# A change to a kernel

A Trainium2 kernel in raw Bass. Each change is traced through the code before it is run; then its result is given, and at the end why.

## The inputs

From the reference program:

~~~python
D_MODEL = 1024
BATCH = 1
SEQ = 512
DEPTH = 2
MEM_LEN = 256
D_FF = 2816
CONV_CH = 256
CONV_W = 31
SC_CH = 256
SC_W = 3
N_HEADS = 8
HEAD_DIM = 64
ATT_W = N_HEADS * HEAD_DIM
IDX_HEADS = 4
IDX_DIM = 64
TOPK_MAX = 256
Q_BLOCK = 128
ROPE_THETA = 10000.0
XA_HEADS = 4
XA_DIM = D_MODEL // XA_HEADS
MIX_W = CONV_CH + SC_CH + ATT_W
SPLIT_SIZES = (CONV_CH, CONV_CH,
               SC_CH, SC_CH, SC_CH,
               ATT_W, ATT_W, ATT_W,
               IDX_HEADS * IDX_DIM, IDX_DIM, IDX_HEADS)
N_IN = sum(SPLIT_SIZES)
SPLIT_POINTS = tuple(int(v) for v in np.cumsum(SPLIT_SIZES)[:-1])
IDX_SCALE = (IDX_HEADS ** -0.5) * (IDX_DIM ** -0.5)
RET_HEADS = 4
RET_QK_DIM = 64
RET_V_DIM = 128
RET_CHUNK = 128
DIFF_HEADS = 4
DIFF_HEAD_DIM = 64
DIFF_V_DIM = 2 * DIFF_HEAD_DIM
FFN_HIDDEN = ((int(math.ceil(8 * D_MODEL / 3)) + 255) // 256) * 256
NORM_EPS = 1e-6
RET_Q_W = RET_HEADS * RET_QK_DIM
RET_V_W = RET_HEADS * RET_V_DIM
DIFF_V_W = DIFF_HEADS * DIFF_V_DIM
def setup_inputs(seed=0):
    out = dict(first_inputs(seed))
    for name, value in second_inputs(seed + 1).items():
        if name != "x":
            out[name + "_2"] = value
    return out
def setup_inputs(seed=0):
    import zlib
    import numpy as np
    out = dict(_drawn_inputs(seed))
    spreads = {}
    factors = {'ffn1_norm': 3.291,
     'conf_ln_g': 4.903,
     'conf_ln_b': 4.841,
     'xa_norm': 8.0,
     'mem_norm': 8.0,
     'ffn2_norm': 5.337,
     'final_norm': 3.314,
     'ret_norm_2': 17.005,
     'diff_norm_2': 12.894,
     'ffn_norm_2': 2.979,
     'final_norm_2': 8.119}
    for name, (base, spread) in spreads.items():
        noise = np.random.default_rng([zlib.crc32(name.encode()), seed]).standard_normal(out[name].shape)
        drawn = base * np.exp(spread * noise) if base else spread * noise
        out[name] = __import__('jax').numpy.asarray(drawn.astype(out[name].dtype))
    for name, factor in factors.items():
        out[name] = (out[name] * factor).astype(out[name].dtype)
    return out
~~~

## The kernel

This version passes the check below. Parts that the changes do not touch are left out, as marked.

~~~python
import math
from contextlib import ExitStack, contextmanager
import numpy as np
import concourse.bass as bass
from concourse import mybir
F32 = mybir.dt.float32
F32R = mybir.dt.float32r
I32 = mybir.dt.int32
ACT = mybir.ActivationFunctionType
ALU = mybir.AluOpType
AX_X = mybir.AxisListType.X
P = 128
S = 512
D = 1024
F = 2816
KT = D // P
NQ = S // P
MEM = 256
RING = 4
CH = KT * P
BIG = 1e30
TAKEN = -3e38
EPS = 1e-6
LN_EPS = 1e-5
TAPS, SC_TAPS = 31, 3
TOPK = 128
ROUNDS = TOPK // 8
PAD, SC_PAD = TAPS - 1, SC_TAPS - 1
MADE, ADDED = 2 * TAPS, 2 * TAPS - 2
LOG_GAMMA = [math.log(1.0 - 2.0 ** (-5 - h)) for h in range(4)]
SLOPE = [2.0 ** (-8.0 * (h + 1) / 4) for h in range(4)]
LAM_INIT = [0.8 - 0.6 * math.exp(-0.3 * m) for m in range(2)]
TWO_PI = (6.28125, 0.0019350051879882812, 2 * math.pi - 6.28125 - 0.0019350051879882812)
ROUND = 1.5 * 2 ** 23
C_ID, C_ONE, C_ROT, C_DIST, C_NEG, C_DEC, C_BIG, C_INV = 0, 128, 256, 384, 896, 1408, 1920, 2048
C_N = C_INV + 1
G_FFN1, G_FINAL, G_MIX, G_XA, G_MEM, G_FFN2, G_ATTN2, G_FINAL2, G_FFNN2 = 0, 16, 24, 40, 56, 72, 88, 104, 112
G_DW, G_DWB = 128, 252
G_JOINT = 280
G_LNG, G_LNB, G_SC, G_RET, G_DIF = 256, 260, 264, 276, 278
G_N = 3 * P
IN1 = ([(3072, 68), (2816, 128), (2944, 128)]
       + [(128 * c, 128) for c in range(10)]
       + [(1280 + 128 * c, 128) for c in range(12)])
N_IN1 = len(IN1)
C_AV, C_AG, C_BG, C_CG, C_BH, C_Q, C_K, C_V = 3, 5, 7, 9, 11, 13, 17, 21
R_Q, R_K, R_V, R_G, D_Q, D_K, D_V = 0, 2, 4, 8, 12, 16, 20
NORM0 = R_G + 9
F_GROUPS = [(0, 8), (8, 8), (16, 6)]
F_TILES = F // P
N_FFN = 2 * F_TILES + KT * len(F_GROUPS)
O_MIX = N_FFN
O_OUT = O_MIX + len(IN1)
O_WQ = O_OUT + 8
O_KV = O_WQ + 8
O_WO = O_KV + 16
O_FFN2 = O_WO + 8
N_L1 = O_FFN2 + N_FFN
O2_OUT = 24
O2_FFN = O2_OUT + 8
N_L2 = O2_FFN + N_FFN
L1_AT = [0, N_L1]
L2_AT = [2 * N_L1, 2 * N_L1 + N_L2]
LAG = 3
ROPES, SCORES1, PV1 = 11, 48, 12
TAP_STEPS = range(7, 24)
def taps_at(c):
    n = len(TAP_STEPS)
    return range((c - TAP_STEPS[0]) * MADE // n, (c - TAP_STEPS[0] + 1) * MADE // n) if c in TAP_STEPS else range(0)
def rounds_before(p):
    return min(3 * ROUNDS, 3 * (p - 5) if p < 13 else 24 + 9 * (p - 13) // 4 if p < 21 else 42 + 2 * (p - 21))
WTILES = [0, 128, 384, 768]
def constants():
    c = np.zeros((P, C_N), np.float32)
    p = np.arange(P)[:, None]
    m = np.arange(S)[None, :]
    c[:, C_ID:C_ID + P] = np.eye(P)
    for j in range(P):
        c[j + 32 if j % 64 < 32 else j - 32, C_ROT + j] = -1.0 if j % 64 < 32 else 1.0
    dist = 384 + p - m
    c[:, C_DIST:C_DIST + S] = dist
    c[:, C_NEG:C_NEG + S] = np.where(dist >= 0, 0.0, -BIG)
    c[:, C_DEC:C_DEC + S] = np.where(m - p >= 0, m - p, 1e9)
    c[:, C_BIG:C_BIG + P] = np.where(np.arange(P)[None, :] <= p, 0.0, BIG)
    inv = (10000.0 ** (-np.arange(0, 64, 2) / 64)).astype(np.float32)
    c[:, C_INV] = inv[np.arange(P) % 32]
    c[:, C_ONE:C_ONE + P] = 1.0
    return c
class At:
    def __init__(self, base, i=0):
        self.base, self.i = base, i
        self.slot, self.no, self.turn = base % RING, base + 4 * i, base // RING + i
    def plus(self, c):
        return At(self.base + c, self.i)
class Chain:
    def __init__(self, sem):
        self.sem, self.base, self.k = sem, 0, 0
    def done(self, eng, ins):
        ins.then_inc(self.sem, 1)
        self.k += 1
        eng.wait_ge(self.sem, self.base + self.k)
    @contextmanager
    def loop(self, eng, start, end, per):
        base, k = self.base, self.k
        with eng.Fori(start, end) as i:
            self.base = base + (i - start) * per
            yield i
            assert self.k == k + per, f"per should be {self.k - k}"
        self.base, self.k = base, k + per * (end - start)
def two_blocks(nc, A, out):
    ctx = ExitStack()
    with ctx:
        def sb(name, shape, dt=F32):
            return ctx.enter_context(nc.sbuf_tensor(name, shape, dt))
        def sem(name):
            return ctx.enter_context(nc.semaphore(name))
# ... lines 117 to 124 left out
        mem = sb("mem", [P, 16140])
        with ExitStack() as operands:
            u_hi, u_lo, h_hi, h_lo = (
                operands.enter_context(nc.sbuf_tensor(n, [P, KT * S], F32R)) for n in ("u_hi", "u_lo", "h_hi", "h_lo"))
        spare = sb("spare", [P, 4 * KT * S])
        U_HI, U_LO, H_HI = 0, KT, 2 * KT
        bank = [ctx.enter_context(nc.psum_tensor(f"bank{i}", [P, S], F32)) for i in range(8)]
        def from_slot(n):
            return [bank[(n + i) % RING] for i in range(RING)] + bank[RING:]
        def view(at, n):
            return mem[:, at:at + n]
        def tile(t, k, n=1):
            if isinstance(k, int):
                return t[:, k * S:(k + n) * S]
            return t[:, bass.ds(k * S, n * S)]
        def col(k):
            return par[:, k:k + 1] if isinstance(k, int) else par[:, bass.ds(k, 1)]
        def f32(ap):
            return ap.bitcast(F32)
        ident, rot = const[:, C_ID:C_ID + P], const[:, C_ROT:C_ROT + P]
        ones = const[:, C_ONE:C_ONE + P]
        one = const[:, C_ONE:C_ONE + 1]
        y_buf = [view(13572, S), view(14084, S)]
        square, diag = y_buf
        rope_t = view(14596, S)
        sumsq = rope_t
        conv = [view(15108, S), view(15620, S)]
        gate_t, tanh_t, up_t = view(0, S), view(S, S), view(2 * S, S)
        sp = [tile(spare, U_HI + i) for i in range(4)]
        prob = [tile(spare, U_HI + 4 + i) for i in range(4)]
        px = [p_[:, 0:MEM] for p_ in prob]
        dsp = [[tile(spare, U_HI + 2 * b + i) for i in range(2)] for b in range(4)]
        dp = [[tile(spare, U_LO + 2 * b + i) for i in range(2)] for b in range(4)]
        q_t, k_t, v_t = view(0, 2048), view(2048, 2048), view(4096, 2048)
        work = [view(6144 + WTILES[t], P * (t + 1)) for t in range(NQ)]
        pt = [view(11520, 2048), view(7424, 2048)]
        q_idx = [view(7424 + S * h, S) for h in range(2)]
        a_pad = [view(9472 + (PAD + S) * i, PAD + S) for i in range(2)]
        k_idx = view(10556, S)
        yb_t = k_idx
        tap_t = [tile(spare, H_HI + 6 + i) for i in (0, 1, KT, KT + 1)]
        relu_t = [view(11520 + S * i, S) for i in range(2)]
        c_pad = [view(11520 + (SC_PAD + S) * i, SC_PAD + S) for i in range(2)]
        b_gate = [view(12548 + S * i, S) for i in range(2)]
        qx = view(0, 4096)
        km, vm = view(4096, 2048), view(6144, 2048)
        mem_in = view(8192, 2048)
        ptx = [view(10240 + 1024 * i, 1024) for i in range(2)]
        vx_t = [view(12800 + MEM * i, MEM) for i in range(2)]
        rq_t, rk_t, rv_t = view(0, 1024), view(1024, 1024), view(2048, 2048)
        dq_t, dk_t, dv_t = view(11264, 2048), view(2048, 2048), view(0, 2048)
        head_d = rope_t
        z_t = view(4096, 2048)
        table = [view(6144 + S * i, S) for i in range(2)]
        sd = view(7168, 2048)
        d_pt = [sd, view(9216, 2048)]
        gate_s = view(9216, 2048)
        zsq = conv
        x_in = view(0, 4096)
        par_in = view(8192, G_N)
        pos_i = view(9216, S).bitcast(I32)
        ang, turns, cos_half, x_sq = view(9728, S), view(10752, S), view(11264, S), view(11776, NQ * D)
        lam_in = view(10240, 2 * 4 * 64)
        y_out = tile(spare, U_HI, KT)
        z_in = view(2048, 4096)
        j_sq, j_sum = view(2048, 4096), view(6144, S)
        j_diag, j_scale = y_buf[0], view(11264, S)
        neg_max = [small[:, i:i + 1] for i in range(8)]
        row_sum = [small[:, 8 + i:9 + i] for i in range(8)]
        row_inv = [small[:, 16 + i:17 + i] for i in range(8)]
        var, inv = small[:, 24:28], small[:, 28:32]
        ln_var, ln_inv = small[:, 32:36], small[:, 36:40]
        w_idx = small[:, 40:56]
        max8 = small[:, 56:64]
        h_var, h_inv = small[:, 64:80], small[:, 80:96]
        minus_half = small[:, 96:112]
        neg_lam = small[:, 112:114]
        lam_s = small[:, 114:118]
# ... lines 203 to 205 left out
        D_BANK = ((4, 5), (0, 1))
        V_BANK = (7, 4)
        R_BANK = (6, 5)
        S_BANK, T_BANK = (4, 5, 3), (6, 7)
# ... lines 210 to 228 left out
        wi_tr, wi_set = sem("wi_tr"), sem("wi_set")
        idx_mm, idx_relu, idx_add = sem("idx_mm"), sem("idx_relu"), sem("idx_add")
        pads, a_tanh, a_glu = sem("pads"), sem("a_tanh"), sem("a_glu")
        tap_made, tap_added = sem("tap_made"), sem("tap_added")
# ... lines 233 to 245 left out
        chain_v, chain_a, chain_p = sem("chain_v"), sem("chain_a"), sem("chain_p")
        W = {n: A[n].rearrange("l (k p) n -> l p k n", p=P) for n in (
# ... lines 248 to 252 left out
            def load(p, w, l, k0, kn, c, width=P):
                sp_e.wait_ge(split, p.no + 1)
                dst = raw[:, p.slot, 0:kn * P].rearrange("p (k n) -> p k n", n=P)[:, :, 0:width]
                cols = slice(c, c + width) if isinstance(c, int) else bass.ds(c, width)
                sp_e.dma_start(dst, w[l, :, k0:k0 + kn, cols]).then_inc(raw_in[p.slot], 16)
            def load_ffn(n, l, gate, up, down, ahead=0):
                for f0, fn in F_GROUPS:
                    with sp_e.Fori(0 if f0 else ahead, fn // 2) as i:
                        for j in range(4):
                            load(At(n + j, i), W[up if j % 2 else gate], l, 0, KT, (i * 2 + (f0 + j // 2)) * P)
                    n = n + 2 * fn
                    with sp_e.Fori(0, 2) as i:
                        for j in range(4):
                            load(At(n + j, i), W[down], l, f0, fn, (i * 4 + j) * P)
                    n = n + 8
            def load_plain(n, l, name, chunks):
                with sp_e.Fori(0, chunks // 4) as i:
                    for j in range(4):
                        load(At(n + j, i), W[name], l, 0, KT, (i * 4 + j) * P)
# ... lines 272 to 322 left out
        def _(pe):
            mm = nc.tensor.matmul
            def chunk(p, rhs_hi, rhs_lo, kn=KT, last=None, n=S, ks=None):
# ... lines 326 to 330 left out
                for k in ks:
                    if last is not None and k >= kn - 2:
                        pe.wait_ge(last[0], last[1] - (kn - 1 - k))
                    w = slice(k * P, (k + 1) * P)
# ... lines 335 to 341 left out
            def stat(q):
                pe.wait_ge(sq_sum, 8 * q)
                for t in range(NQ):
                    ins = mm(bank[7][:, t:t + 1], sumsq[:, t * P:(t + 1) * P], one, start=True, stop=True)
                if q == 8:
                    for t in range(NQ):
                        ins = mm(bank[7][:, NQ + t:NQ + t + 1], j_sum[:, t * P:(t + 1) * P], one, start=True, stop=True)
                ins.then_inc(stat_mm, 1)
            def spread(q):
                pe.wait_ge(stat_diag, q + 1)
                mm(bank[7][:, :], ones, diag, start=True, stop=True).then_inc(stat_bc, 1)
            def first_two(p, q, j, **kw):
                last = (u_ready, 8 * q + 8)
                if j == 0:
                    pe.wait_ge(u_ready, 8 * q + 6)
                chunk(p, u_hi, u_lo, last=last if j == 0 else None)
                if j == (1 if q == 8 else 0) and q:
                    stat(q)
                if j == 1 and q and q != 8:
                    spread(q)
            def result_transpose(k):
                pe.wait_ge(z_rounded, k + 1)
                if k >= 2:
                    pe.wait_ge(x_set, 16 + k - 1)
                for t in range(NQ):
                    ins = nc.tensor.transpose(bank[4 + k % 2][:, t * P:(t + 1) * P], z_in[:, k * S + t * P:k * S + (t + 1) * P], ident)
                ins.then_inc(x_tr, 1)
            def ffn(n, q, f, end=False):
                for g, (f0, fn) in enumerate(F_GROUPS):
                    if g == 0:
                        if not q:
                            for k in range(KT):
                                pe.wait_ge(u_ready, k + 1)
                                chunk(At(n), u_hi, u_lo, ks=range(k, k + 1))
                        for j in range(0 if q else 1, 4):
                            first_two(At(n + j), q, j)
                            if not q and j == 1:
                                pe.wait_ge(par_in_set, 16 * 15)
                                for t in range(3):
                                    ins = nc.tensor.transpose(bank[6][:, t * P:(t + 1) * P], par_in[:, t * P:(t + 1) * P], ident)
                                ins.then_inc(par_tr, 1)
                            if not q and j == 2:
                                spread(0)
                    with pe.Fori(1 if g == 0 else 0, fn // 2) as i:
# ... lines 386 to 402 left out
            def plain(at, chunks, hi, lo, n=S, last=None):
                if last is not None:
                    pe.wait_ge(last[0], last[1] - 2)
                    for j in range(4):
                        chunk(At(at + j), hi, lo, n=n, last=last if j == 0 else None)
                with pe.Fori(0 if last is None else 1, chunks // 4) as i:
                    for j in range(4):
                        chunk(At(at + j, i), hi, lo, n=n)
            def rotate(r0, r, n, src, rows=P):
                pe.wait_ge(taken, n + RING + 1)
                if r >= 2:
                    pe.wait_ge(roped, r0 + r - 1)
                mm(bank[R_BANK[r % 2]][0:rows, :], rot[0:rows, 0:rows], src[0:rows, :], start=True, stop=True).then_inc(rot_mm, 1)
            def transposes(e, src, blocks, to, width=P):
                for j in range(blocks):
                    ins = nc.tensor.transpose(bank[to][:, j * P:(j + 1) * P], src[:, j * P:(j + 1) * P], ident)
                ins.then_inc(e, 1)
            def v_transpose(v0, i, n, c, blocks=NQ, src=None, banks=T_BANK):
                pe.wait_ge(taken, n + RING + 1)
                if i >= 2:
                    pe.wait_ge(v_set, v0 + i - 1)
                transposes(v_tr, src if src is not None else y_buf[c % 2], blocks, banks[c % 2])
            pe.wait_ge(first_in, 32)
            nc.tensor.transpose(bank[3][:, 0:2 * KT], par_in[0:2 * KT, 0:P], const[0:2 * KT, C_ID:C_ID + 2 * KT]).then_inc(par_tr, 1)
            for t in range(NQ):
                pe.wait_ge(x_landed[t], 16)
            for k in range(KT):
                if k >= 4:
                    pe.wait_ge(x_set, k - 3)
                for t in range(NQ):
                    ins = nc.tensor.transpose(bank[4 + k % 4][:, t * P:(t + 1) * P],
                                              x_in[:, t * D + k * P:t * D + (k + 1) * P], ident)
                ins.then_inc(x_tr, 1)
            for l in range(2):
                L = L1_AT[l]
                turned = from_slot(L + O_OUT)
                ffn(L, 4 * l, 2 * l)
                n0, q, r0 = L + O_MIX, 4 * l + 1, ROPES * l
                for c in range(N_IN1):
                    if c < 2:
                        first_two(At(n0 + c), q, c)
                    else:
                        chunk(At(n0 + c), u_hi, u_lo)
                    p = c - 1
                    if p == 0:
                        rotate(r0, 0, n0, y_buf[0], 64)
                        for t in range(NQ):
                            ins = nc.tensor.transpose(bank[7][:, 4 * t:4 * t + 4], y_buf[0][64:68, t * P:(t + 1) * P],
                                                      const[64:68, C_ID + 64:C_ID + 68])
                        ins.then_inc(wi_tr, 1)
                    if 1 <= p < 3:
                        rotate(r0, p, n0 + p, y_buf[p % 2])
                    if C_Q <= p < C_V:
                        rotate(r0, 3 + p - C_Q, n0 + p, y_buf[p % 2])
                    if p == 4:
                        pe.wait_ge(roped, r0 + 3)
                        pe.wait_ge(k_low, 16 * (l + 1))
                        for i in range(12):
                            t, h = 1 + i // 4, i % 4
                            rows = slice(64 * (h % 2), 64 * (h % 2) + 64)
                            if i >= 2:
                                pe.wait_ge(idx_relu, 12 * l + i - 1)
                            mm(bank[S_BANK[i % 2]][:, 0:P * (t + 1)], q_idx[h // 2][rows, t * P:(t + 1) * P],
                               k_idx[rows, 0:P * (t + 1)], start=True, stop=True).then_inc(idx_mm, 1)
                    if p >= C_V:
                        v_transpose(12 * l, p - C_V, n0 + p, p, banks=V_BANK)
                v_transpose(12 * l, 3, n0 + N_IN1 - 1, N_IN1 - 1, banks=V_BANK)
                s0, pv0 = SCORES1 * l, PV1 * l
                pe.wait_ge(roped, r0 + ROPES)
                pe.wait_ge(taken, n0 + N_IN1 + RING)
                pe.wait_ge(v_set, 12 * l + 4)
                def pv_sparse(h):
                    pe.wait_ge(t_set, s0 + 4 * h + 4)
                    if h >= 4 and h % 2 == 0:
                        pe.wait_ge(o_ready, PV1 * l + h // 2 - 1)
                    o = turned[(h // 2) % 2]
                    rows = slice(64 * (h % 2), 64 * (h % 2) + 64)
                    for j in range(NQ):
                        ins = mm(o[rows, j * P:S], v_t[:, j * S + 64 * h:j * S + 64 * h + 64],
                                 pt[h % 2][:, j * S + j * P:(j + 1) * S], start=j == 0, stop=j == NQ - 1)
                    ins.then_inc(pv_mm, 1)
                for i in range(32 + LAG + 2):
                    if i < 32:
                        h, t = i // 4, i % 4
                        rows = slice(64 * (h % 2), 64 * (h % 2) + 64)
                        if i >= 3:
                            pe.wait_ge(s_min, s0 + i - 2)
                        mm(turned[S_BANK[i % 3]][:, 0:P * (t + 1)],
                           q_t[rows, (h // 2) * S + t * P:(h // 2) * S + (t + 1) * P],
                           k_t[rows, (h // 2) * S:(h // 2) * S + P * (t + 1)], start=True, stop=True).then_inc(s_mm, 1)
                    n = i - LAG
                    if 0 <= n < 32:
                        pe.wait_ge(p_norm, s0 + n + 1)
                        if n >= 2:
# ... lines 497 to 569 left out
            for l in range(2):
                L = L2_AT[l]
# ... lines 572 to 574 left out
                def r_scores(h, j):
                    i = 4 * h + j
                    rows = slice(64 * (h % 2), 64 * (h % 2) + 64)
                    if i >= 2:
                        pe.wait_ge(r_dec, 16 * l + i - 1)
                    mm(bank[S_BANK[i % 2]][:, 0:S - j * P], rk_t[rows, (h // 2) * S + j * P:(h // 2) * S + (j + 1) * P],
                       rq_t[rows, (h // 2) * S + j * P:(h // 2 + 1) * S], start=True, stop=True).then_inc(r_mm, 1)
                def r_values(h, j):
                    pe.wait_ge(r_dec, 16 * l + 4 * h + j + 1)
                    if j == 0 and h >= 1:
                        pe.wait_ge(z_sq, e0 + h)
                    ins = mm(bank[6][:, j * P:S], rv_t[:, j * S + h * P:j * S + (h + 1) * P],
                             sd[:, j * S:(j + 1) * S - j * P], start=j == 0, stop=j == NQ - 1)
                    if j == NQ - 1:
                        ins.then_inc(rpv_mm, 1)
                def head_stat(h, first, to):
                    pe.wait_ge(z_sq, e0 + first + h + 1)
                    if first and h:
                        pe.wait_ge(z_norm, e0 + first + h)
                    for t in range(NQ):
                        ins = mm(turned[to][:, 4 * h + t:4 * h + t + 1], zsq[h % 2][:, t * P:(t + 1) * P], one,
                                 start=True, stop=True)
                    ins.then_inc(z_mm, 1)
                def head_spread(h, first, banks):
                    pe.wait_ge(h_d, e0 + first + h + 1)
                    if h >= 2 and not first:
                        pe.wait_ge(z_norm, e0 + first + h - 1)
                    mm(turned[banks[h % 2]][:, :], ones, head_d, start=True, stop=True).then_inc(h_bc, 1)
# ... lines 603 to 693 left out
        def _(act):
            a = nc.scalar.activation
            chain = Chain(chain_a)
            def round_weights(p, ahead=RING):
                act.wait_ge(raw_in[p.slot], (p.turn + (1 + ahead // 4)) * 16)
                if ahead:
                    act.wait_ge(tiles, p.no + 1)
                a(w_hi[:, p.slot, :], raw[:, p.slot, :], ACT.Copy).then_inc(rounded, 1)
            def finish(q, k, gain):
                a(tile(u_hi, k), tile(x, k), ACT.Copy, scale=col(gain)).then_inc(u_rounded, 1)
            def keep_rstd(q):
                act.wait_ge(stat_bc, q + 1)
                a(rstd[:, :], bank[7][:, :], ACT.Copy).then_inc(rstd_set, 1)
            def step(p, more=True):
                if more:
                    round_weights(p)
            def ffn(n, q, f, gain, more=True, joint=False):
                for g, (f0, fn) in enumerate(F_GROUPS):
                    def pair(p, f_at, h_at):
                        step(p)
                        act.wait_ge(taken, p.no + RING + 1)
                        a(tanh_t, gate_t, ACT.Tanh, scale=0.5).then_inc(f_tanh, 1)
                        step(p.plus(1))
                        act.wait_ge(f_prod, F_TILES * f + f_at + 1)
                        a(tile(h_hi, h_at), gate_t, ACT.Copy).then_inc(f_rounded, 1)
# ... lines 719 to 733 left out
                    def down(p, k, more):
                        step(p, more)
                        if end:
                            act.wait_ge(taken, p.no + RING + 1)
                            finish(q + 1, k, gain + k)
                        if end and joint:
                            a(tile(j_sq, k), tile(x, k), ACT.Square, scale=col(G_FINAL + k)).then_inc(j_squared, 1)
                    if end and not more:
                        for k in range(KT):
                            step(At(n + k), k < 4)
# ... lines 744 to 750 left out
            def plain_finish(n, q, gain):
                with act.Fori(0, 2) as i:
                    for j in range(4):
                        step(At(n + j, i))
                        act.wait_ge(taken, At(n + j, i).no + RING + 1)
                        finish(q, i * 4 + j, i * 4 + (gain + j))
            def v_store(i, c, dst, blocks=NQ, banks=T_BANK):
                act.wait_ge(v_tr, i + 1)
                a(dst, bank[banks[c % 2]][:, 0:blocks * P].rearrange("p (j n) -> p j n", n=P), ACT.Copy)\
                    .then_inc(v_set, 1)
            for k in range(KT):
                act.wait_ge(x_tr, k + 1)
                a(tile(x, k), bank[4 + k % 4][:, :], ACT.Copy).then_inc(x_set, 1)
                if k == 0:
                    act.wait_ge(par_set, 1)
                act.wait_ge(x_set, k + 1)
                finish(0, k, G_FFN1 + k)
                if k % 2:
                    round_weights(At(k // 2), 0)
            for t in range(NQ):
                act.wait_ge(x_landed[t], 16)
                a(x_sq[:, t * D:(t + 1) * D], x_in[:, t * D:(t + 1) * D], ACT.Square, accum_out=var[:, t:t + 1]).then_inc(x_squared, 1)
            act.wait_ge(tab_set, 1)
            act.wait_ge(pool_set, 3)
            a(sin_t[:, :], cos_t[:, :], ACT.Sin, scale=0.5)
            a(cos_half, cos_t[:, :], ACT.Sin, scale=0.5, bias=half_pi).then_inc(tab_sin, 1)
            act.wait_ge(par_set, 2)
            a(lam_s, lam_s, ACT.Exp).then_inc(tab_sin, 1)
            keep_rstd(0)
            act.wait_ge(par_set, 3)
            for l in range(2):
                L = L1_AT[l]
                turned = from_slot(L + O_OUT)
                ffn(L, 4 * l, 2 * l, G_MIX + 8 * l)
                n0, q, r0 = L + O_MIX, 4 * l + 1, ROPES * l
                for c in range(N_IN1):
                    step(At(n0 + c))
                    if c == 1:
                        keep_rstd(q)
                    p = c - 1
                    if p == 4:
                        for i in range(12):
                            act.wait_ge(idx_mm, 12 * l + i + 1)
                            if i >= 2:
                                act.wait_ge(idx_add, 12 * l + i - 1)
                            n = P * (i // 4 + 2)
                            a(relu_t[i % 2][:, 0:n], bank[S_BANK[i % 2]][:, 0:n], ACT.Relu).then_inc(idx_relu, 1)
                    if c in (C_AG, C_AG + 1):
                        act.wait_ge(taken, n0 + c + RING + 1)
                        a(y_buf[c % 2], y_buf[c % 2], ACT.Tanh, scale=0.5).then_inc(a_tanh, 1)
                    for n in taps_at(c):
                        i, j = n % 2, n // 2
                        if n < 2:
                            act.wait_ge(a_glu, 4 * l + i + 1)
                        if n >= 6:
                            act.wait_ge(tap_added, ADDED * l + n - 5)
                        w, src = col(G_DW + 2 * (TAPS * l + j) + i), a_pad[i][:, j:j + S]
                        if j == 0:
                            ins = a(conv[i], src, ACT.Identity, scale=w, bias=col(G_DWB + 2 * l + i))
                        else:
                            ins = a(tap_t[n % 4], src, ACT.Copy, scale=w)
                        ins.then_inc(tap_made, 1)
                    if c in (C_BH + 3, C_BH + 5):
                        i = (c - C_BH - 3) // 2
                        act.wait_ge(y_made, 2 * l + i + 1)
                        a(tile(h_hi, 2 + i), yb_t, ACT.Copy).then_inc(y_rounded, 1)
                    if p >= C_V:
                        i = p - C_V
                        v_store(12 * l + i, p, v_t.rearrange("p (j n) -> p j n", j=NQ)[:, :, i * P:(i + 1) * P], banks=V_BANK)
                v_store(12 * l + 3, N_IN1 - 1, v_t.rearrange("p (j n) -> p j n", j=NQ)[:, :, 3 * P:4 * P], banks=V_BANK)
                s0 = SCORES1 * l
                for i in range(32 + LAG + 3):
                    n = i - LAG
                    if 0 <= n < 32:
                        h, t = n // 4, n % 4
                        act.wait_ge(t_mm, s0 + n + 1)
                        if h >= 2 and t == 0:
                            act.wait_ge(pv_mm, PV1 * l + h - 1)
# ... lines 829 to 902 left out
            for l in range(2):
                L = L2_AT[l]
                turned = from_slot(L + O2_OUT)
                q, v0, e0 = 8 + 2 * l, 24 + 8 * l, 8 * l
                def decay(h):
                    if h >= 2:
                        act.wait_ge(r_dec, 16 * l + 4 * (h - 2) + 4)
                    a(table[h % 2], const[:, C_DEC:C_DEC + S], ACT.Exp, scale=LOG_GAMMA[h]).then_inc(dec_set, 1)
                def head_square(h, first, done, to):
                    act.wait_ge(done, (4 * l if done is rpv_mm else 2 * PV1 + 4 * l) + h + 1)
                    if h >= 2:
                        act.wait_ge(z_mm, e0 + first + h - 1)
                    a(tile(z_t, h), turned[to][:, :], ACT.Copy)
                    a(zsq[h % 2], turned[to][:, :], ACT.Square).then_inc(z_sq, 1)
                def head_round(h, first):
                    act.wait_ge(z_norm, e0 + first + h + 1)
                    a(tile(h_hi, first + h), tile(z_t, h), ACT.Copy).then_inc(o_rounded, 1)
# ... lines 920 to 980 left out
        def _(v):
            tt, ts, stt = nc.vector.tensor_tensor, nc.vector.tensor_scalar, nc.vector.scalar_tensor_tensor
            chain = Chain(chain_v)
            def rest_of_weights(p, ahead=RING):
                v.wait_ge(rounded, p.no + ahead + 1)
                tt(w_lo[:, p.slot, :], raw[:, p.slot, :], f32(w_hi[:, p.slot, :]), ALU.subtract).then_inc(split, 1)
            def rest(dst_hi, dst_lo, src, scale, e):
                stt(dst_lo, src, scale, f32(dst_hi), ALU.mult, ALU.subtract).then_inc(e, 1)
            def scaled(dst, p, factor=1.0, rows=P):
                v.wait_ge(tiles, p.no + 1)
                stt(dst[0:rows, :], bank[p.slot][0:rows, :], factor, rstd[0:rows, :], ALU.mult, ALU.mult).then_inc(taken, 1)
            def make_diag(values, to, e):
                for t in range(NQ):
                    ins = ts(to[:, t * P:(t + 1) * P], ident, values[:, t:t + 1], None, ALU.mult)
                ins.then_inc(e, 1)
# ... lines 996 to 1010 left out
            def finish(q, k, gain):
                v.wait_ge(u_rounded, k + 8 * q + 1)
                rest(tile(u_hi, k), tile(u_lo, k), tile(x, k), col(gain), u_ready)
            def residual(p, k, factor):
                v.wait_ge(tiles, p.no + 1)
                stt(tile(x, k), bank[p.slot][:, :], factor, tile(x, k), ALU.mult, ALU.add).then_inc(taken, 1)
            def result(k):
                v.wait_ge(x_tr, 8 + k + 1)
                nc.vector.tensor_copy(y_out.rearrange("p (t d) -> p t d", t=NQ)[:, :, k * P:(k + 1) * P],
                                      bank[4 + k % 2][:, :].rearrange("p (t n) -> p t n", n=P)).then_inc(x_set, 1)
            def ffn(n, q, f, gain, factor, more=True):
                for g, (f0, fn) in enumerate(F_GROUPS):
                    def gate(p, f_at):
                        if f_at is not None:
                            v.wait_ge(f_ready, F_TILES * f + (f_at - 1) + 1)
                        v.wait_ge(tiles, p.no + 1)
                        tt(gate_t, bank[p.slot][:, :], rstd[:, :], ALU.mult).then_inc(taken, 1)
                    def up(p, f_at, h_at):
                        v.wait_ge(tiles, p.no + 1)
                        tt(up_t, bank[p.slot][:, :], rstd[:, :], ALU.mult).then_inc(taken, 1)
                        v.wait_ge(f_tanh, F_TILES * f + f_at + 1)
                        chain.done(v, stt(gate_t, tanh_t, 1.0, gate_t, ALU.add, ALU.mult))
                        tt(gate_t, gate_t, up_t, ALU.mult).then_inc(f_prod, 1)
                        rest_of_weights(p)
                        v.wait_ge(f_rounded, F_TILES * f + f_at + 1)
                        rest(tile(h_hi, h_at), tile(h_lo, h_at), gate_t, 1.0, f_ready)
# ... lines 1037 to 1052 left out
                    end = g == len(F_GROUPS) - 1
                    if end and not more:
                        for k in range(KT):
                            residual(At(n + k), k, factor)
# ... lines 1057 to 1070 left out
            def plain_finish(n, q, gain):
                with v.Fori(0, 2) as i:
                    for j in range(4):
                        residual(At(n + j, i), i * 4 + j, 1.0)
                        rest_of_weights(At(n + j, i))
                        finish(q, i * 4 + j, i * 4 + (gain + j))
            def normalise(i, p, s_at):
                v.wait_ge(p_exp, s_at + 1)
                chain.done(v, nc.vector.reciprocal(row_inv[i % 4], row_sum[i % 4]))
                ts(p, p, row_inv[i % 4], None, ALU.mult).then_inc(p_norm, 1)
# ... lines 1081 to 1124 left out
            for l in range(2):
                L = L1_AT[l]
# ... lines 1127 to 1129 left out
                def combine(r, p, dst, rows=P, between=None):
                    v.wait_ge(rot_mm, r0 + r + 1)
                    chain.done(v, tt(rope_t[0:rows, :], bank[R_BANK[r % 2]][0:rows, :], sin_t[0:rows, :], ALU.mult))
                    if between:
                        between()
                    v.wait_ge(cos_mul, r0 + r + 1)
                    tt(dst[0:rows, :], rope_t[0:rows, :], y_buf[p % 2][0:rows, :], ALU.add).then_inc(roped, 1)
                    v.wait_ge(roped, r0 + r + 1)
                def top_rounds(first, last):
                    for n in range(first, min(last, 3 * ROUNDS)):
                        w = work[1 + n // ROUNDS]
                        chain.done(v, nc.vector.max(max8, w))
                        chain.done(v, nc.vector.match_replace(w, max8, w, TAKEN))
                def take(c):
# ... lines 1144 to 1156 left out
                    elif c < C_BH:
                        if c == C_CG:
                            for i in range(2):
                                chain.done(v, nc.vector.memset(c_pad[i][:, 0:SC_PAD], 0.0))
                        scaled(c_pad[c - C_CG][:, SC_PAD:], at)
                    elif c < C_Q:
                        scaled(y_buf[c % 2], at)
                        v.wait_ge(taken, n0 + c + RING + 1)
                        cp = c_pad[c - C_BH][:, SC_PAD:]
                        chain.done(v, tt(cp, cp, y_buf[c % 2], ALU.mult))
                    elif c < C_K:
                        scaled(y_buf[c % 2], at, -0.125)
                    else:
                        if c >= C_V + 2:
                            v.wait_ge(v_tr, 12 * l + c - 2 - C_V + 1)
                        scaled(y_buf[c % 2], at)
                def rounds():
                    top_rounds(rounds_before(p), rounds_before(p + 1))
                for c in range(N_IN1):
                    if c == 0:
                        rest_of_weights(At(n0))
                        norm_scale(q)
                        continue
                    if c == 1:
                        v.wait_ge(rstd_set, q + 1)
                        take(0)
                    take(c)
                    rest_of_weights(At(n0 + c))
                    p = c - 1
                    if p == 0:
                        combine(0, 0, k_idx, 64)
                        v.wait_ge(wi_tr, l + 1)
                        ts(w_idx, bank[7][:, 0:16], 1.0 / 16, None, ALU.mult).then_inc(wi_set, 1)
                    if 1 <= p < 3:
                        combine(p, p, q_idx[p - 1])
                    if p == 4:
                        v.wait_ge(wi_set, l + 1)
                        for i in range(12):
                            t, h = 1 + i // 4, i % 4
                            v.wait_ge(idx_relu, 12 * l + i + 1)
                            if h:
                                v.wait_ge(idx_add, 12 * l + i)
                            n = P * (t + 1)
                            base = work[t] if h else const[:, C_NEG + S - n:C_NEG + S]
                            stt(work[t], relu_t[i % 2][:, 0:n], w_idx[:, 4 * t + h:4 * t + h + 1], base, ALU.mult, ALU.add)\
                                .then_inc(idx_add, 1)
                        v.wait_ge(idx_add, 12 * l + 12)
                    if p in (C_AG, C_AG + 1):
                        i = p - C_AG
                        v.wait_ge(a_tanh, 2 * l + i + 1)
                        ap = a_pad[i][:, PAD:]
                        stt(ap, y_buf[p % 2], 1.0, ap, ALU.add, ALU.mult).then_inc(a_glu, 1)
                        v.wait_ge(a_glu, 4 * l + i + 1)
                    if p in (C_BH + 1, C_BH + 3):
                        i = (p - C_BH - 1) // 2
                        if i:
                            v.wait_ge(y_ready, 4 * l + 1)
                        g = G_SC + 2 * SC_TAPS * l + i
                        chain.done(v, ts(yb_t, c_pad[i][:, 0:S], col(g), None, ALU.mult))
                        for j in (1, 2):
                            chain.done(v, stt(yb_t, c_pad[i][:, j:j + S], col(g + 2 * j), yb_t, ALU.mult, ALU.add))
                        tt(yb_t, yb_t, b_gate[i], ALU.mult).then_inc(y_made, 1)
                    if p in (C_BH + 2, C_BH + 4):
                        i = (p - C_BH - 2) // 2
                        v.wait_ge(y_rounded, 4 * l + i + 1)
                        rest(tile(h_hi, 2 + i), tile(h_lo, 2 + i), yb_t, 1.0, y_ready)
                    if C_Q <= p < C_K:
                        combine(3 + p - C_Q, p, tile(q_t, p - C_Q), between=rounds)
                    if C_K <= p < C_V:
                        combine(3 + p - C_Q, p, tile(k_t, p - C_K), between=rounds)
                    if p >= 5 and not C_Q <= p < C_V:
                        rounds()
                for t in range(1, NQ):
                    ins = ts(work[t], work[t], TAKEN / 2, BIG, ALU.is_gt, ALU.mult)
                ins.then_inc(masked, 1)
                v.wait_ge(masked, l + 1)
                s0 = SCORES1 * l
                for i in range(32 + LAG + 3):
                    if i < 32:
                        t = i % 4
                        n = P * (t + 1)
                        v.wait_ge(s_mm, s0 + i + 1)
                        mask = work[t] if t else const[:, C_BIG:C_BIG + P]
                        nc.vector.tensor_tensor_reduce(sp[i % 4][:, 0:n], turned[S_BANK[i % 3]][:, 0:n], mask, 1.0, BIG,
                                                       ALU.add, ALU.min, neg_max[i % 4]).then_inc(s_min, 1)
                    if 1 <= i < 33:
                        normalise(i - 1, prob[(i - 1) % 4][:, 0:P * ((i - 1) % 4 + 1)], s0 + i - 1)
                    n = i - LAG - 3
                    if n >= 0 and n % 8 == 7:
                        g = n // 8
                        v.wait_ge(o_rounded, PV1 * l + g + 1)
                        rest(tile(h_hi, 4 + g), tile(h_lo, 4 + g), turned[g % 2][:, :], 1.0, o_ready)
                    if i == 9:
                        v.wait_ge(ln_mean, l + 1)
                        for c in range(2):
                            stt(conv[c], turned[2][:, :], -1.0 / 256, conv[c], ALU.mult, ALU.add).then_inc(ln_cent, 1)
                    if i == 12:
                        v.wait_ge(ln_mm, l + 1)
                        ts(ln_var, turned[2][:, 0:NQ], 1.0 / 256, LN_EPS, ALU.mult, ALU.add).then_inc(ln_v, 1)
                    if i == 14:
                        v.wait_ge(ln_i, l + 1)
                        make_diag(ln_inv, rope_t, ln_d)
                    if i == 16:
                        v.wait_ge(ln_bc, l + 1)
                        for c in range(2):
                            tt(conv[c], turned[2][:, :], conv[c], ALU.mult).then_inc(ln_y, 1)
                    if i in (19, 20):
# ... lines 1264 to 1308 left out
                for i in range(16 + LAG + 3):
                    if i < 16:
                        v.wait_ge(s_mm, s0 + i + 1)
                        nc.vector.tensor_reduce(neg_max[i % 4], turned[S_BANK[i % 3]][:, 0:MEM], AX_X, ALU.min).then_inc(s_min, 1)
                    if 1 <= i < 17:
                        normalise(i - 1, px[(i - 1) % 4], s0 + i - 1)
# ... lines 1315 to 1323 left out
            for l in range(2):
                L = L2_AT[l]
                turned = from_slot(L + O2_OUT)
                q, v0, e0 = 8 + 2 * l, 24 + 8 * l, 8 * l
                def head_var(heads, h0, h1, to):
                    v.wait_ge(z_mm, e0 + heads)
                    ts(h_var[:, 4 * h0:4 * h1], turned[to][:, 4 * h0:4 * h1], 1.0 / P, EPS, ALU.mult, ALU.add).then_inc(h_v, 1)
                def head_diag(h, first):
                    v.wait_ge(h_i, 5 * l + (2 + h if first else 1))
                    make_diag(h_inv[:, 4 * h:4 * h + 4], head_d, h_d)
                def head_norm(h, first, gain, src):
                    v.wait_ge(h_bc, e0 + first + h + 1)
                    z = tile(z_t, h)
                    ins = stt(z, z, col(gain + l), src, ALU.mult, ALU.mult)
                    if first == 0:
                        chain.done(v, ins)
                        ins = stt(z, z, 0.5, tile(gate_s, h), ALU.mult, ALU.mult)
                    ins.then_inc(z_norm, 1)
                def head_rest(h, first):
                    v.wait_ge(o_rounded, 2 * PV1 + e0 + first + h + 1)
                    rest(tile(h_hi, first + h), tile(h_lo, first + h), tile(z_t, h), 1.0, o_ready)
# ... lines 1345 to 1402 left out
                for i in range(16 + LAG + 2):
                    if i < 16:
# ... lines 1405 to 1412 left out
                        for j in range(2):
                            ins = nc.vector.tensor_tensor_reduce(
                                dsp[b][j][:, 0:n], turned[D_BANK[i % 2][j]][:, 0:n], table[h % 2][:, S - n:S], 1.0, 2 * BIG,
                                ALU.add, ALU.min, neg_max[2 * b + j])
                        ins.then_inc(s_min, 1)
                    if 1 <= i < 17:
# ... lines 1419 to 1449 left out
        def _(pool):
            tt, ts = nc.gpsimd.tensor_tensor, nc.gpsimd.tensor_scalar
            chain = Chain(chain_p)
            def add_square(k):
                chain.done(pool, tt(square, tile(x, k), tile(x, k), ALU.mult))
                tt(sumsq, sumsq, square, ALU.add).then_inc(sq_sum, 1)
            def clear_sum():
                chain.done(pool, nc.gpsimd.memset(sumsq, 0.0))
# ... lines 1458 to 1472 left out
            def norm_inv(q):
                pool.wait_ge(stat_var, q + 1)
                if q == 8:
                    chain.done(pool, tt(j_inv, j_var, minus_half[:, 0:NQ], ALU.pow))
                tt(inv, var, minus_half[:, 0:NQ], ALU.pow).then_inc(stat_inv, 1)
# ... lines 1478 to 1482 left out
            for l in range(2):
                L = L1_AT[l]
# ... lines 1485 to 1491 left out
                def times_cos(r, p, rows=P):
                    pool.wait_ge(rot_mm, r0 + r + 1)
                    y = y_buf[p % 2][0:rows, :]
                    tt(y, y, cos_t[0:rows, :], ALU.mult).then_inc(cos_mul, 1)
# ... lines 1496 to 1498 left out
                for c in range(4, N_IN1):
                    p = c - 1
                    if C_Q <= p < C_V:
                        times_cos(3 + p - C_Q, p)
                    for n in taps_at(c):
                        if n < 2:
# ... lines 1505 to 1523 left out
            for l in range(2):
                L = L2_AT[l]
# ... lines 1526 to 1538 left out
INPUTS = [
# ... lines 1540 to 1545 left out
def kernel(**inputs):
    import concourse.bacc as bacc
    from concourse.bass_utils import run_bass_kernel_spmd as run
    nc = bacc.Bacc("TRN2", target_bir_lowering=False, num_devices=1)
    arrays = {f"in_{name}": np.ascontiguousarray(inputs[name]) for name in INPUTS}
    arrays["in_consts"] = constants()
    aps = {name[3:]: nc.dram_tensor(name, a.shape, mybir.dt.from_np(a.dtype), kind="ExternalInput").ap()
           for name, a in arrays.items()}
    out = nc.dram_tensor("out", (1, S, D), F32, kind="ExternalOutput").ap()
    two_blocks(nc, aps, out)
    r = run(nc, [arrays], core_ids=[0])
    return r.results[0]["out"]
~~~

## The check

Each version is built for the chip and then run in the instruction-level simulator with its race detector on. The run must end, and the outputs must be finite and agree with the reference within bounds. A version can fail by a data race, a semaphore race, a deadlock, NaN or inf, wrong values, a read of memory that it has not written, or a refusal by the build. The simulator fills memory that was never written with NaN and refuses most reads of bytes that still belong to an earlier tile. The race detector takes semaphore waits and drains, with what follows from them, as order. Queue order serves between TensorE's matmuls and transposes, except in the row-tile case below; on another engine it does not order a compute instruction's write after an earlier compute instruction's read, whatever the distance. It also counts as data races, when nothing orders them, two engines on one PSUM bank and 32-partition quadrant, reads included; two matmuls from different row tiles of one tiling mode into one bank and quadrant; and two Pool instructions in which different Q7 cores both read or both write the same 16 partitions, the cores being counted from each operand's start partition. A wait on an engine's compute instruction covers its earlier compute instructions. Most reads of SBUF or PSUM bytes last written under another tensor's name are refused, padding included.

## Change 1, to the kernel above

~~~diff
--- before.py
+++ after.py
@@ -68,7 +68,7 @@
     n = len(TAP_STEPS)
     return range((c - TAP_STEPS[0]) * MADE // n, (c - TAP_STEPS[0] + 1) * MADE // n) if c in TAP_STEPS else range(0)
 def rounds_before(p):
-    return min(3 * ROUNDS, 3 * (p - 5) if p < 13 else 24 + 9 * (p - 13) // 4 if p < 21 else 42 + 2 * (p - 21))
+    return min(3 * ROUNDS, 3 * (p - 6) if p < 14 else 24 + 9 * (p - 14) // 4 if p < 22 else 42 + 3 * (p - 22))
 WTILES = [0, 128, 384, 768]
 def constants():
     c = np.zeros((P, C_N), np.float32)
@@ -163,7 +163,7 @@
         k_idx = view(10556, S)
         yb_t = k_idx
         tap_t = [tile(spare, H_HI + 6 + i) for i in (0, 1, KT, KT + 1)]
-        relu_t = [view(11520 + S * i, S) for i in range(2)]
+        relu_t = [view(8448 + S * i, S) for i in range(2)]
         c_pad = [view(11520 + (SC_PAD + S) * i, SC_PAD + S) for i in range(2)]
         b_gate = [view(12548 + S * i, S) for i in range(2)]
         qx = view(0, 4096)
@@ -457,7 +457,8 @@
                     if p == 4:
                         pe.wait_ge(roped, r0 + 3)
                         pe.wait_ge(k_low, 16 * (l + 1))
-                        for i in range(12):
+                    if 4 <= p < 10:
+                        for i in (2 * p - 8, 2 * p - 7):
                             t, h = 1 + i // 4, i % 4
                             rows = slice(64 * (h % 2), 64 * (h % 2) + 64)
                             if i >= 2:
@@ -788,8 +789,8 @@
                     if c == 1:
                         keep_rstd(q)
                     p = c - 1
-                    if p == 4:
-                        for i in range(12):
+                    if 4 <= p < 10:
+                        for i in (2 * p - 8, 2 * p - 7):
                             act.wait_ge(idx_mm, 12 * l + i + 1)
                             if i >= 2:
                                 act.wait_ge(idx_add, 12 * l + i - 1)
@@ -1191,7 +1192,8 @@
                         combine(p, p, q_idx[p - 1])
                     if p == 4:
                         v.wait_ge(wi_set, l + 1)
-                        for i in range(12):
+                    if 4 <= p < 10:
+                        for i in (2 * p - 8, 2 * p - 7):
                             t, h = 1 + i // 4, i % 4
                             v.wait_ge(idx_relu, 12 * l + i + 1)
                             if h:
@@ -1200,7 +1202,8 @@
                             base = work[t] if h else const[:, C_NEG + S - n:C_NEG + S]
                             stt(work[t], relu_t[i % 2][:, 0:n], w_idx[:, 4 * t + h:4 * t + h + 1], base, ALU.mult, ALU.add)\
                                 .then_inc(idx_add, 1)
-                        v.wait_ge(idx_add, 12 * l + 12)
+                        if p % 2:
+                            v.wait_ge(idx_add, 12 * l + 2 * p - 6)
                     if p in (C_AG, C_AG + 1):
                         i = p - C_AG
                         v.wait_ge(a_tanh, 2 * l + i + 1)
@@ -1224,7 +1227,7 @@
                         combine(3 + p - C_Q, p, tile(q_t, p - C_Q), between=rounds)
                     if C_K <= p < C_V:
                         combine(3 + p - C_Q, p, tile(k_t, p - C_K), between=rounds)
-                    if p >= 5 and not C_Q <= p < C_V:
+                    if p >= 6 and not C_Q <= p < C_V:
                         rounds()
                 for t in range(1, NQ):
                     ins = ts(work[t], work[t], TAKEN / 2, BIG, ALU.is_gt, ALU.mult)
~~~

### Trace

1. Hunks in order.
 - `rounds_before`: a new piecewise schedule of the 48 top-k rounds.
 - `relu_t`: base moves from 11520 to 8448 in `mem`, so [8448, 8960) and [8960, 9472).
 - PE: index matmuls go from 12 at p=4 to two per p for p=4..9 (banks 4 and 5, `idx_mm`, `idx_relu`).
 - ACT: the relus are split the same way (`idx_relu`, `idx_add`).
 - DVE: the adds are split the same way (`work[t]`, `w_idx`, `idx_add`).
 - DVE: the closing wait becomes 12l+2p-6 on odd p.
 - DVE: the round guard becomes `p >= 6`.

2. Rounds by hand.
 - rounds_before gives 0 at p=6, 3 at 7, 18 at 12, 21 at 13 and 24 at 14 (24+0).
 - It gives 30 at 17 (24+27//4), 33 at 18, 37 at 20, 39 at 21 (24+63//4), 42 at 22, 45 at 23 and 48 at 24.
 - The last trip is c=24, p=23, which runs rounds 45 to 47.
 - Calls come at p=6..12 and p=21..23 from the last guard, and at p=13..20 through `between=rounds`. Each p in 6..23 calls once and the ranges abut, so all 48 rounds run, 16 per tile. The chain count per layer stays 96.

3. Could a round read `work` before its sum is complete?
 - The indices at p are 2p-8 and 2p-7: p=4 gives 0,1; p=5 gives 2,3; p=7 gives 6,7; p=9 gives 10,11. With t = 1+i//4, `work[1]` ends at p=5, `work[2]` at p=7 and `work[3]` at p=9.
 - The waits are 12l+4, 12l+8 and 12l+12, exactly the adds so far.
 - Rounds on `work[1]` start at p=6. Round 16, the first on `work[2]`, falls at p=11 (15 to 18). Round 32, the first on `work[3]`, falls at p=17 (30 to 33). Each comes after its own wait, and the adds issued among the rounds at p=6..9 touch other tiles.

4. The accumulation itself. Add i with h=1..3 waits `idx_add` 12l+i, which add i-1 brings. With h=0 it reads `const` and writes a fresh tile, so no earlier sum is needed. `wi_set` is waited once at p=4, and nothing printed rewrites `w_idx` before p=9.

5. Does the relu double buffer hold across trips?
 - ACT relu i waits `idx_mm` 12l+i+1 and, for i>=2, `idx_add` 12l+i-1. That covers add i-2, the previous reader of `relu_t[i % 2]`.
 - For i=2 at p=5 the wait is 12l+1, met by add 0 at p=4. For i=11 it is 12l+10, met by add 9 at p=8.
 - PE matmul i waits `idx_relu` 12l+i-1, covering relu i-2, the previous reader of bank 4 or 5.
 - For layer 1, `idx_add` 12 of layer 0 has been met by DVE's own wait long before. Nothing else printed increments these semaphores.

6. The new home of `relu_t`: which live buffer meets [8448, 9472)?
 - `work[3]` ends at 6912+512 = 7424. `q_idx` covers [7424, 8448), and `a_pad` starts at 9472. Neither is touched, and the largest relu width is 512.
 - `pt[1]` is [7424, 9472). ACT stores to it in the attention loop, after waiting `t_mm`. PE issues that work only after waiting `taken` for the last projection, which DVE increments long after add 11 has met its wait at p=9. So the relu reads are over by then.
 - `par_in` [8192, 8576) is transposed by PE in the first ffn. Its reads are covered because ACT's `idx_mm` wait covers earlier PE instructions.
 - `pos_i` [9216, 9728) belongs to the angle table, and ACT waits `tab_set` and `pool_set` before the sines.

7. Layer 1 against layer 0's `mem_in` [8192, 10240).
 - The load sits in omitted lines. Its range also covers `q_idx[1]`, most of the `a_pad` area and part of `pt[1]`, so an early load would already destroy values the printed code still needs. The move to 8448 adds no byte outside `pt[1]`.
 - Readers of `mem_in` on PE are covered by `idx_mm`. DVE readers belong to the memory normalisation, before the second FFN. Later waits link them to ACT: `taken` and `f_prod` from DVE in the FFN.

8. Why the move is needed: `c_pad[0]` starts at 11520 and DVE memsets it at c=9, while indices 8..11 now run at c=9 and c=10. With the new base they no longer meet. Does `c_pad` lose an order that the old relus gave? Layer 0's `ptx[1]` [11264, 12288) is read by PE, and DVE has since waited `tiles` many times. `x_sq` was written by ACT, and DVE has since waited `rounded`. Both are closed.

9. Other operands live longer now.
 - `k_idx` is also `yb_t`, first written by DVE at p=12. The last matmul to read it is i=11 at p=9; relu 11 waits `idx_mm` 12l+12 and DVE add 11 waits `idx_relu` 12l+12, so DVE's write follows.
 - The read of `q_idx` ends at the same point.
 - The PE waits on `roped` r0+3 and `k_low` remain at p=4, ahead of every matmul in program order.

10. Banks 4 and 5 through p=9.
 - Rotations r=0..2 use 6, 5, 6 at p=0..2, and `roped` r0+3 closes them. Chunks use banks 0 to 3, and stat and spread use 7 before this span.
 - The next user of bank 5 is rotation 4 at p=14. It waits `taken` for its own projection, which follows DVE's wait on `idx_relu` 12.
 - Bank 4 is next used by `v_transpose` at p=22, under the same kind of wait.
 - Row tiles: i%2 equals h%2, so rows 0–63 always go to bank 4 and rows 64–127 to bank 5. The PSUM page of the Trainium skill counts two row tiles in one bank as a collision; these never share one.

11. Can the interleaving deadlock?
 - At c=5, PE runs chunk 5 and matmuls 0,1; ACT runs relus 0,1 and then waits `taken` for c=5, which DVE gave in `take(5)` before adds 0,1.
 - At c=6, DVE does adds 2,3 and then waits `a_tanh` 2l+1, which ACT gave at c=5.
 - At c=7, ACT does relus 4,5 and then, for tap 1, waits `a_glu` 4l+2. DVE raises that after adds 4,5 and after `a_tanh` 2l+2 from c=6.
 - At c=8 and c=9, ACT's taps wait on Pool's `tap_added`. The printed Pool loop has no other work until p=13; its tap lines are omitted, but they keep the schedule of `taps_at`.
 - `rest_of_weights` at c waits `rounded` from ACT's `step` at c, issued ahead of the relus. No circle appears.

12. The omitted `chunk`, `take` and part of the Pool loop are not in the diff, and nothing above rests on their text. Operands keep their kinds: PSUM to SBUF on ACT, SBUF on DVE. The riskiest new access is ACT's write at [8448, 9472) for later indices. It is closed against readers by `act.wait_ge(idx_add, 12 * l + i - 1)` and against neighbours by `q_idx` ending at 8448 and `a_pad` starting at 9472. The early rounds are closed by `v.wait_ge(idx_add, 12 * l + 2 * p - 6)`. The forecast is a pass; the remaining doubt lies in the unseen load of `mem_in`.

Verdict before the run: it passes the check (chance of passing: 93 in 100).

### Result

The version passed the check. It also gave the right result on a Trainium2 chip.

## Why change 1 passed

A near version failed with a data race:

~~~text
RaceCondition: Single-core race (core 0)
WRITE(mem) without proper synchronization with prior op WRITE(mem) which is DVE instruction #303, but this WRITE is only synchronized with DVE instructions through #295.
Prior Instruction I-20326 : DVE Memset wait:S[chain_v]>=52 out=[dt.float32@mem_set+11520:[[16140, 128], [1, 2]]] mode=Const constant=0  update:S[chain_v]++1
Current Instruction I-15133 : ACT Activation wait:S[idx_add]>=7 out=[dt.float32@mem_set+11520:[[16140, 128], [1, 512]]] in=[dt.float32@bank4_set:[[512, 128], [1, 512]], 0, 1, 0] func=ActivationFunctionType.Relu  update:S[idx_relu]++1
  Fil
~~~

From that version to this one:

~~~diff
--- before.py
+++ after.py
@@ -164,5 +164,5 @@
         yb_t = k_idx
         tap_t = [tile(spare, H_HI + 6 + i) for i in (0, 1, KT, KT + 1)]
-        relu_t = [view(11520 + S * i, S) for i in range(2)]
+        relu_t = [view(8448 + S * i, S) for i in range(2)]
         c_pad = [view(11520 + (SC_PAD + S) * i, SC_PAD + S) for i in range(2)]
         b_gate = [view(12548 + S * i, S) for i in range(2)]
~~~

Spreading the index scores over p=4..9 makes relus 8 to 11 run at c=9 and c=10, where `c_pad` is already coming alive. At c=9 DVE runs `nc.vector.memset(c_pad[i][:, 0:SC_PAD], 0.0)` inside `take(c)`, before adds 8 and 9.

Of the adds, ACT's relu 8 waits only through `idx_add` 12l+7 (its other wait, `idx_mm`, is on PE), that is for adds up to 6, issued at c=8. Nothing orders it against the memset. In the parent all twelve relus ran at p=4, and DVE waited for `idx_add` 12l+12 before it reached c=9.

The near version shows this pair. Its memset writes 2 columns at 11520. The ACT activation with `S[idx_add]>=7` writes 512 columns at 11520, which is relu 8 of layer 0 (width 512 for t=3), synchronized only through DVE #295 while the memset is #303. The rule comes from the message and the check: two engines' writes to the same bytes need a wait between them.

Moving `relu_t` to 8448 gives [8448, 9472), between `q_idx`, which ends at 8448, and `a_pad`, which starts at 9472. `pt[1]` shares those bytes only in the later attention loop. The other new risk, top-k rounds on unfinished sums, is closed by `v.wait_ge(idx_add, 12 * l + 2 * p - 6)`.

The trace in hindsight. The forecast was right. Step 8 decided it: it named the c=9 memset and indices 8 to 11, the clash in the near version's message.

Step 7 is false in "also covers `q_idx[1]`": `mem_in` starts at 8192, so it covers only the upper 256 of that buffer's 512 columns. Step 10 is false in "rotation 4 at p=14": rotation 3 at p=13 is the next user of bank 5, since `R_BANK[1]` is 5. It is false again in "`v_transpose` at p=22": p=21 is odd and takes bank 4. The `taken` waits still close both banks.

Step 12 is false in "nothing above rests on their text": step 11 rests on Pool's tap lines and on the branch of `take` for c=5, both left out. Step 7 on the `mem_in` load and readers, and step 11 on Pool, rested partly on left-out lines. The pass settles these doubts in the simulator; the chip result was also right.

To carry over. When work is spread over later loop trips, compare its scratch buffer's address range with every buffer first written in those trips, and check whether the existing waits cover that first write.
